# A change to a kernel

A Trainium2 kernel in raw Bass for eight cores. Each change is traced through the code before it is run; then its result is given, and at the end why.

## The inputs

From the reference program:

~~~python
D_MODEL = 1024
BATCH = 8
SEQ = 4096
DEPTH = 1
CHUNK = 64
EPS = 1e-6
POOL_WIDTH = D_MODEL
POOL_WINDOWS = (2, 4, 8, 16)
POOL_GROUPS = len(POOL_WINDOWS)
POOL_GROUP_DIM = POOL_WIDTH // POOL_GROUPS
GLA_HEADS = 4
GLA_KEY_DIM = D_MODEL // 2
GLA_VAL_DIM = D_MODEL
GLA_HEAD_K = GLA_KEY_DIM // GLA_HEADS
GLA_HEAD_V = GLA_VAL_DIM // GLA_HEADS
GLA_GATE_RANK = 16
GLA_GATE_NORMALIZER = 16.0
SPLITS = (
    POOL_WIDTH,
    POOL_WIDTH,
    GLA_KEY_DIM,
    GLA_KEY_DIM,
    GLA_VAL_DIM,
    GLA_VAL_DIM,
    GLA_GATE_RANK,
    D_MODEL,
    D_MODEL,
)
IN_WIDTH = sum(SPLITS)
SPLIT_POINTS = tuple(int(v) for v in np.cumsum(SPLITS)[:-1])
def setup_inputs(seed: int = 0) -> dict:
    key = jax.random.key(seed)
    ks = jax.random.split(key, 16)
    D = D_MODEL
    f32 = jnp.float32
    nrm = lambda k, shape, s: (jax.random.normal(k, shape, f32) * s)
    return {
        "x": nrm(ks[0], (BATCH, SEQ, D), 1.0),
        "c": nrm(ks[1], (BATCH, D), 1.0),
        "g_norm": 1.0 + nrm(ks[2], (DEPTH, D), 0.02),
        "w_ada": nrm(ks[3], (DEPTH, D, 3 * D), 0.5 * D ** -0.5),
        "b_ada": nrm(ks[4], (DEPTH, 3 * D), 0.02),
        "w_in": nrm(ks[5], (DEPTH, D, IN_WIDTH), D ** -0.5),
        "w_pool_group": nrm(ks[6], (DEPTH, POOL_GROUPS, POOL_GROUP_DIM, POOL_GROUP_DIM), POOL_GROUP_DIM ** -0.5),
        "pool_scale": 1.0 + nrm(ks[7], (DEPTH, POOL_WIDTH), 0.1),
        "w_alpha_up": nrm(ks[8], (DEPTH, GLA_GATE_RANK, GLA_KEY_DIM), GLA_GATE_RANK ** -0.5),
        "b_alpha": nrm(ks[9], (DEPTH, GLA_KEY_DIM), 0.1),
        "g_gla_head": 1.0 + nrm(ks[10], (DEPTH, GLA_HEAD_V), 0.02),
        "w_pool_out": nrm(ks[11], (DEPTH, POOL_WIDTH, D), POOL_WIDTH ** -0.5),
        "w_gla_out": nrm(ks[12], (DEPTH, GLA_VAL_DIM, D), GLA_VAL_DIM ** -0.5),
        "w_out": nrm(ks[13], (DEPTH, D, D), D ** -0.5),
        "g_final": 1.0 + nrm(ks[14], (D,), 0.02),
    }
~~~

## The kernel

This version passes the check below. Parts that the changes do not touch are left out, as marked.

~~~python
import math
from contextlib import ExitStack
import numpy as np
import concourse.bass as bass
import concourse.mybir as mybir
from concourse.bass_utils import run_bass_kernel_spmd
F32 = mybir.dt.float32
BF16 = mybir.dt.bfloat16
ALU = mybir.AluOpType
AF = mybir.ActivationFunctionType
_DTSIZE = {F32: 4, BF16: 2}
D = 1024
T = 512
NSUB = T // 128
# ... lines 15 to 22 stand in the diff
         "mgp0": ("w_in", 5136), "mgp1": ("w_in", 5648), "mgg0": ("w_in", 6160), "mgg1": ("w_in", 6672),
         "wpo0": ("w_pool_out", 0), "wpo1": ("w_pool_out", 512), "wgo0": ("w_gla_out", 0), "wgo1": ("w_gla_out", 512),
         "wo0": ("w_out", 0), "wo1": ("w_out", 512)}
AL_COL = 5120
# ... lines 27 to 46 stand in the diff
         "q": ("q", 0, 0), "k": ("k", 0, 0), "wo0": ("wo", 0, 0), "wo1": ("wo", 0, 0)}
FIRST.update({b + h: (b, 0, 4 * int(h)) for b in ("gg", "mgp", "wpo", "mgg", "wgo") for h in "01"})
BLAST = {"v0": ("v", 3), "v1": ("v", 3), "gg0": ("gg", 3), "gg1": ("gg", 7), "q": ("q", 3), "k": ("k", 3),
         "pv0": ("pv", 1), "pg0": ("pg", 1), "pv1": ("pv", 5), "pg1": ("pg", 5),
# ... lines 51 to 60 stand in the diff
class Arena:
    def __init__(self, t):
        self.t = t
        self.off = 0
    def alloc(self, nbytes):
        off = (self.off + 63) // 64 * 64
        self.off = off + nbytes
        return off
    def view(self, off, shape, dtype):
        nfree = 1
        for s in shape[1:]:
            nfree *= s
        nbytes = nfree * _DTSIZE[dtype]
        assert off % 4 == 0 and nbytes % 4 == 0
        ap = self.t[0:shape[0], off // 4:(off + nbytes) // 4]
        if dtype != F32:
            ap = ap.bitcast(dtype)
        if len(shape) == 3:
            ap = ap.rearrange("p (a b) -> p a b", b=shape[2])
        elif len(shape) == 4:
            ap = ap.rearrange("p (a b c) -> p a b c", b=shape[2], c=shape[3])
        return ap
    def new(self, shape, dtype):
        nfree = 1
        for s in shape[1:]:
            nfree *= s
        return self.view(self.alloc(nfree * _DTSIZE[dtype]), shape, dtype)
class Once:
    def __init__(self, e):
        self.e = e
        self.passed = {}
    def wait_ge(self, sem, val):
        if val <= 0 or self.passed.get(sem.name, 0) >= val:
            return
# ... lines 95 to 163 stand in the diff
        out.append(("wgo", 1, j))
        if j == 4:
            out.append(("XG", 2, 1))
    out += [("wo", 0, 0), ("wo", 0, 1), ("al", 2, 0), ("wo", 0, 2), ("up", 2, 0), ("wo", 0, 3), ("us", 2, 0)]
# ... lines 168 to 172 left out
def tile_steps(ti, NT):
# ... lines 174 to 201 left out
    fill = [("gg", j) for j in range(8)] + [("mgp", j) for j in range(4)] + [("wpo", j) for j in range(4)]
    fill += [("mgp", j) for j in range(4, 8)] + [("wpo", j) for j in range(4, 8)] + [("mgg", j) for j in range(8)]
    for f, (name, j) in enumerate(fill):
# ... lines 205 to 228 left out
        if f in (8, 12, 17, 19):
            out.append(("xr", ti, (8, 12, 17, 19).index(f)))
        if nxt and f == 29:
            out.append(("XG", ti + 1, 1))
    out += [("wgo", ti, j) for j in range(8)]
# ... lines 234 to 251 stand in the diff
    blocks = stream(NT)
    for m, (name, ti) in enumerate(blocks):
        if m < 6:
            step = ENTER[TURN[m]][0]
        else:
            kind, i = BLAST[blocks[m - 6][0]]
# ... lines 258 to 266 left out
def psum_turns(order):
    bank, before, number = {}, {}, {}
# ... lines 269 to 271 left out
    def take(kind, ti, i):
        nonlocal p
        nb = KIND[kind]
        count[kind] = count.get(kind, 0) + 1
# ... lines 276 to 281 stand in the diff
            if p + nb > 6:
                p = 0
            b0 = p
            p = (p + nb) % 6
        bank[(kind, ti, i)] = b0
        before[(kind, ti, i)] = [held[b] for b in range(b0, b0 + nb) if held[b] is not None]
        for b in range(b0, b0 + nb):
            held[b] = (kind, ti, i)
    for step, ti, i in order:
# ... lines 291 to 295 left out
        elif step == "S2":
            take("O", ti, i)
            take("dS", ti, i)
        elif step == "XP":
# ... lines 300 to 305 stand in the diff
        elif step in KIND:
            take(step, ti, i)
    return bank, before, number
def build_nc(NT):
    nc = bass.Bass("TRN2", target_bir_lowering=False)
    NTOK = NT * T
    dr = {}
    def din(name, shape):
        dr[name] = nc.dram_tensor(name, list(shape), F32, kind="ExternalInput").ap()
# ... lines 315 to 320 stand in the diff
    din("w_alpha_up", [128, 512])
    din("g_final", [D])
    y_out = nc.dram_tensor("y", [NTOK, D], F32, kind="ExternalOutput").ap()
# ... lines 324 to 326 left out
    bank, before, number = psum_turns(order)
    blocks = stream(NT)
    place = {b: m for m, b in enumerate(blocks)}
    landed, copied = {}, {}
    count = {}
    for name, home, _, _, _ in PAIR:
        count["d_in_" + home] = count.get("d_in_" + home, 0) + 16
        landed[name] = ("d_in_" + home, count["d_in_" + home])
    for st in order:
        for name in USE:
            if FIRST[name] == st:
                key = "d_keep_" + HOME[name]
                count[key] = count.get(key, 0) + 16
                copied[name] = (key, count[key])
    with ExitStack() as es:
        SB = es.enter_context(nc.sbuf_tensor("arena", [128, 53200], F32))
        PS = es.enter_context(nc.psum_tensor("ps", [128, 8 * 512], F32))
        A = Arena(SB)
        trimask = A.new([128, 128], BF16)
        ident = A.new([128, 128], BF16)
        identf = A.new([128, 128], F32)
        onesf = A.new([128, 128], F32)
        cmask = A.new([128, 512], BF16)
# ... lines 350 to 356 stand in the diff
        gfin_bc = A.new([128, D], F32)
        w_up = A.new([128, 512], BF16)
        wal = A.new([128, 8, 32], BF16)
# ... lines 360 to 370 left out
        hT = [A.new([128, 8, T], BF16) for _ in range(2)]
        alT = A.new([128, T], BF16)
        scs = [A.new([128, 4, 128], BF16) for _ in range(2)]
        offQ, offV, offY, offM, offYP = (A.alloc(n * 1024) for n in (12, 8, 8, 8, 8))
        offP = A.alloc(24 * 1024)
        offY1, offV1, offM1 = offP, offP + 8192, offP + 16384
        offYP1 = A.alloc(8 * 1024)
        offQ1 = A.alloc(12 * 1024)
# ... lines 379 to 388 left out
        offYo = A.alloc(16 * 1024)
# ... lines 390 to 395 left out
        geb, genb = gl, gcum
        hn = [A.view(offG + 2048 * i, [128, D], BF16) for i in range(4)]
        xch = [A.view(offG + 2048 * i, [128, T], F32) for i in range(4)]
# ... lines 399 to 421 stand in the diff
        def ps1(kind, ti, i, n=1):
            b = bank[(kind, ti, i)]
            return PS[:, b * 512:(b + n) * 512]
        def ps_bf(kind, ti, i, n=1):
            return ps1(kind, ti, i, n).bitcast(BF16)
# ... lines 427 to 434 left out
            if n < 8:
                return x_in[n], S["d_xs%d" % n], 16
            return xt[n % 2], S["d_x%d" % (n % 2)], 16 * ((n - 8) // 2 + 1)
# ... lines 438 to 446 stand in the diff
            w = Once(eng)
# ... lines 448 to 454 stand in the diff
                        w.wait_ge(S["e_" + k2], done(k2, t2, i2))
            def block_in(name, ti):
                sl, there = place_of(name, ti)
                if there:
                    w.wait_ge(S[there[0]], there[1])
                if ti < 2 and name in ("pv0", "pv1"):
                    w.wait_ge(S["e_FM"], 16 - 8 * int(name[2]))
                if ti < 2 and name in ("wgo0", "wgo1"):
                    w.wait_ge(S["w_sg"], 2 * int(name[3]) + 2)
                if ti < 2 and name in ("wo0", "wo1"):
                    w.wait_ge(S["w_so"], int(name[2]) + 1)
                return sl
            def columns(kind, ti, j, blk, rhs):
                sl = block_in(blk, ti)
                bank_free(kind, ti, j)
                pb = ps1(kind, ti, j)
                c0 = (j % 4) * 128
# ... lines 472 to 474 left out
            def rows(kind, ti, s, blk, lhs, ready=None):
                sl = [block_in(blk + "0", ti), block_in(blk + "1", ti)]
# ... lines 477 to 484 left out
                r.then_inc(S["m_" + kind], 1)
            for step, ti, i in order:
                n = ti * NSUB + i
                o = own(ti)
                hTt = hT[ti % 2]
                if step == "setup":
# ... lines 491 to 503 stand in the diff
                        bank_free("XPd", ti, 0)
                        bank_free("XPa", ti, 0)
                    for k in range(8):
                        pT = ps_bf("XPd" if k < 4 else "XPa", ti, 0, 2).rearrange("p (k t) -> p k t", t=T)
                        r = eng.transpose(out=pT[:, k % 4, i * 128:(i + 1) * 128], in_=hn[i][:, k * 128:(k + 1) * 128], identity=ident)
                    r.then_inc(S["m_XP"], 1)
                elif step == "al":
# ... lines 511 to 514 left out
                    for k in range(8):
                        c0 = 32 * (k % 4)
# ... lines 517 to 546 left out
                elif step == "kTp":
                    w.wait_ge(S["e_k"], done("k", ti, 3))
                    bank_free("kTp", ti, i)
                    pT = ps_bf("kTp", ti, i).rearrange("p (s h t) -> p s h t", h=4, t=128)
                    for s in range(2):
                        for h in range(4):
                            c0 = (2 * i + s) * 128
# ... lines 554 to 583 left out
                elif step == "oTp":
                    w.wait_ge(S["e_O"], n + 1)
                    bank_free("oTp", ti, i)
                    pT = ps_bf("oTp", ti, i).rearrange("p (k t) -> p k t", t=128)
# ... lines 588 to 606 left out
        def scalar(eng):
            w = Once(eng)
            junk_by = (S["x_sq"], 0)
            for step, ti, i in order:
                n = ti * NSUB + i
                o = own(ti)
                hTt = hT[ti % 2]
                if step == "setup":
                    w.wait_ge(S["d_cols"], 16)
                    eng.activation(out=sc_bf, in_=cols[:, 0:8], func=AF.Silu).then_inc(S["k_sc"], 1)
                elif step == "XA":
                    src, there, val = x_of(n)
                    w.wait_ge(there, val)
                    w.wait_ge(S["x_mean"], n - 1)
# ... lines 621 to 637 stand in the diff
                    eng.copy(out=alT, in_=ps1("al", ti, 0)).then_inc(S["e_al"], 1)
                elif step == "up":
                    w.wait_ge(S["k_nb"], 1)
# ... lines 641 to 643 left out
                    for h in range(4):
                        w.wait_ge(S["m_up"], done("up", ti, h))
                        eng.activation(out=gl[:, h, :], in_=ps1("up", ti, h), func=AF.Exp, scale=-1.0, bias=nb_alpha[:, h:h + 1]).then_inc(S["e_up"], 1)
                    w.wait_ge(S["e_up"], done("up", ti, 3))
                    eng.activation(out=gl, in_=gl, func=AF.Ln, scale=1.0, bias=1.0).then_inc(S["g_ln"], 1)
                elif step == "ux":
                    w.wait_ge(S["g_scan"], 4 * (ti + 1))
                    eng.activation(out=geb, in_=gcum, func=AF.Exp, scale=-1.0 / 16, bias=LNQ).then_inc(S["g_geb"], 1)
                    eng.activation(out=decay[ti % 2], in_=gcum[:, :, 127::128], func=AF.Exp, scale=-1.0 / 16).then_inc(S["g_dec"], 1)
                    w.wait_ge(S["g_dec"], ti + 1)
# ... lines 654 to 692 left out
                elif step == "pv":
                    g, cc = divmod(i, 2)
# ... lines 695 to 714 left out
        def vector(eng):
            w = Once(eng)
            adds = {"n": 0}
            for step, ti, i in order:
                n = ti * NSUB + i
                o = own(ti)
                hTt = hT[ti % 2]
                if step == "setup":
# ... lines 723 to 735 left out
                    eng.tensor_scalar(out=nb_alpha, in0=cols[:, 40:44], scalar1=-1.0, scalar2=None, op0=ALU.mult).then_inc(S["k_nb"], 1)
                    w.wait_ge(S["k_const"], 1)
                elif step == "XA" and ti < 2:
# ... lines 739 to 763 stand in the diff
                    eng.transpose(out=rst, in_=rsx[:, ti % 2, :]).then_inc(S["x_turn"], 1)
                elif step == "XG":
                    w.wait_ge(S["d_rb"], 16 * (ti - 1))
                    for k in range(4 * i, 4 * i + 4):
                        w.wait_ge(S["d_xc%d" % (k % 4)], 16 * (2 * (ti - 2) + k // 4 + 1))
                        eng.tensor_tensor(out=xch[k % 4], in0=xch[k % 4], in1=rs_b, op=ALU.mult).then_inc(S["x_mul"], 1)
                elif step == "us":
                    w.wait_ge(S["g_ln"], ti + 1)
                    w.wait_ge(S["k_tri"], 1)
                    for h in range(4):
                        eng.tensor_tensor_scan(out=gcum[:, h, :], data0=cmask, data1=gl[:, h, :], initial=0.0, op0=ALU.mult, op1=ALU.add).then_inc(S["g_scan"], 1)
                elif step == "FM":
                    sl = place_of("pv%d" % (1 - i // 2), 0)[0]
                    for kk in range(4):
                        w.wait_ge(S["m_FM"], 4 * i + kk + 1)
                        eng.tensor_copy(out=sl[:, 4 * (i % 2) + kk, :], in_=ps1("FM", 0, 4 * i + kk)).then_inc(S["e_FM"], 1)
# ... lines 780 to 788 left out
                elif step == "wso":
                    sl, there = place_of("wo%d" % i, 0)
# ... lines 791 to 873 left out
                    eng.tensor_tensor(out=mrg[o][:, i, :], in0=ps1("wpo", ti, i), in1=mrg[o][:, i, :], op=ALU.mult).then_inc(S["e_wpo"], 1)
                elif step == "wsg":
                    sl, there = place_of("wgo%d" % i, 0)
                    w.wait_ge(S[there[0]], there[1])
                    sl = sl.rearrange("p (k two) n -> p k two n", two=2)
# ... lines 879 to 887 left out
                    eng.tensor_tensor(out=tmpG[i % 2], in0=ps1("wgo", ti, i), in1=ypool[o][:, i, :], op=ALU.mult).then_inc(S["w_tmp"], 1)
# ... lines 889 to 894 left out
                    eng.tensor_tensor(out=yy, in0=ps1("wo", ti, i, 2), in1=yy, op=ALU.add).then_inc(S["e_wo"], 1)
# ... lines 896 to 900 left out
        def gpsimd(eng):
            w = Once(eng)
            for step, ti, i in order:
# ... lines 904 to 912 left out
                elif step == "load" and ti == 0:
                    name, key, _, used, kept = PAIR[i]
                    if used:
                        w.wait_ge(S["m_" + used[0]], done(*used))
# ... lines 917 to 923 stand in the diff
                        eng.tensor_copy(out=trimask, in_=ttf).then_inc(S["k_tri"], 1)
                        w.wait_ge(S["k_const"], 1)
                    if name == "pg0":
                        eng.dma_start(out=wal.rearrange("p k n -> p (k n)"), in_=dr["w_al"]).then_inc(S["d_wal"], 16)
                        eng.dma_start(out=w_up, in_=dr["w_alpha_up"]).then_inc(S["d_wup"], 16)
                        eng.dma_start(out=wpg.rearrange("p g k d -> p (g k d)"), in_=dr["w_pool_group"]).then_inc(S["d_wpg"], 16)
                elif step == "XA":
                    w.wait_ge(S["x_sq"], n + 1)
                    if ti < 2:
                        w.wait_ge(S["x_hn"], n - 1)
                        rs = stat[:, 2 + n % 2:3 + n % 2]
                    else:
                        w.wait_ge(S["k_const"], 1)
                        w.wait_ge(S["x_turn"], ti - 3)
                        rs = rsx[:, ti % 2, i:i + 1]
                    eng.tensor_scalar(out=rs, in0=stat[:, n % 2:n % 2 + 1], scalar1=1.0 / D, scalar2=EPS, op0=ALU.mult, op1=ALU.add).then_inc(S["x_mean"], 1)
                    w.wait_ge(S["x_mean"], n + 1)
                    eng.tensor_tensor(out=rs, in0=rs, in1=mhalf[:, 0:1], op=ALU.pow).then_inc(S["x_rs"], 1)
# ... lines 942 to 974 left out
        def sync(eng):
            w = Once(eng)
            def keep_block(name):
                sl, there = place_of(name, 0)
# ... lines 979 to 986 left out
                eng.dma_start(out=scr[USE.index(name)], in_=sl.rearrange("p k n -> p (k n)")).then_inc(S[copied[name][0]], 16)
            for step, ti, i in order:
                n = ti * NSUB + i
                if step == "setup":
                    eng.dma_start(out=cols[:, 0:54], in_=dr["cols"]).then_inc(S["d_cols"], 16)
                elif step == "XL":
                    r0 = ti * T + i * 128
                    if n >= 10:
# ... lines 995 to 1003 stand in the diff
                    w.wait_ge(S["x_turn"], ti - 1)
                    w.wait_ge(S["d_rb"], 16 * (ti - 3))
                    rows_ = rscr[ti % 2].rearrange("(s q) -> s q", q=128)
                    for b in range(4):
                        eng.dma_start(out=rows_[:, 32 * b:32 * b + 32], in_=rst[32 * b:32 * b + 4, :]).then_inc(S["d_rw"], 16)
                elif step == "XB":
                    w.wait_ge(S["d_rw"], 64 * (ti - 1))
                    w.wait_ge(S["x_mul"], 8 * (ti - 2))
                    eng.dma_start(out=rs_b, in_=rscr[ti % 2:ti % 2 + 1, :].to_broadcast([128, T])).then_inc(S["d_rb"], 16)
                elif step == "XT":
                    if i < 4:
                        w.wait_ge(S["e_q"], done("q", ti - 1, 3))
# ... lines 1016 to 1022 stand in the diff
                    w.wait_ge(S["d_xr%d" % i], 16 * ti)
                    if ti == 0:
                        w.wait_ge(S["m_v"], done("v", 1, 3))
                        w.wait_ge(S[copied["v%d" % (i // 2)][0]], copied["v%d" % (i // 2)][1])
                    elif ti == 1:
                        if i < 2:
                            w.wait_ge(S["m_wgo"], done("wgo", 0, 7))
                        else:
                            w.wait_ge(S["m_dS"], done("dS", 0, 3))
                    else:
                        w.wait_ge(S["d_y%d" % i], 16 * (ti - 1))
                    eng.dma_start(out=(yo1 if ti == 1 else yo)[i], in_=dr["x"][r0:r0 + 128, :]).then_inc(S["d_xr%d" % i], 16)
                elif step == "ys":
                    r0 = ti * T + i * 128
                    w.wait_ge(S["f_out"], n + 1)
                    src, key = (yo1[i], "d_yp%d" % i) if ti == 1 else (yo[i], "d_y%d" % i)
                    eng.dma_start(out=y_out[r0:r0 + 128, :], in_=src).then_inc(S[key], 16)
                elif step == "load" and ti == 1:
                    name, t2 = blocks[i]
# ... lines 1042 to 1046 left out
                    else:
                        before_, t3 = blocks[i - 6]
                        kind, j = BLAST[before_]
                        w.wait_ge(S["m_" + kind], done(kind, t3, j))
                    w.wait_ge(S[copied[name][0]], copied[name][1])
                    sl, there = place_of(name, t2)
# ... lines 1053 to 1059 left out
        with nc.Block() as block:
            @block.tensor
            def _(eng):
                tensor(eng)
            @block.scalar
            def _(eng):
                scalar(eng)
            @block.vector
            def _(eng):
                vector(eng)
            @block.gpsimd
            def _(eng):
                gpsimd(eng)
            @block.sync
            def _(eng):
# ... lines 1075 to 1078 left out
    if NT not in _NC_CACHE:
        _NC_CACHE[NT] = build_nc(NT)
    return _NC_CACHE[NT]
def make_in_maps(inputs, NT, cores):
    f = lambda a: np.ascontiguousarray(np.asarray(a, dtype=np.float32))
    w = {nm: np.asarray(inputs[nm][0], dtype=np.float32) for nm in ("w_ada", "w_in", "w_pool_out", "w_gla_out", "w_out")}
    blk = []
    for name, (src, c0) in BLOCK.items():
        b = w[src][:, c0:c0 + 512]
        if name in ("pvT0", "pvT1"):
            blk.append(b.T.reshape(4, 128, D).transpose(1, 0, 2).reshape(128, 4096))
# ... lines 1090 to 1099 stand in the diff
    for b in cores:
        m = dict(shared)
        m["x"] = f(inputs["x"][b, :NT * T])
        m["xT"] = f(m["x"].reshape(NT, T, 8, 128).transpose(0, 3, 2, 1).reshape(NT, 128, 8 * T))
# ... lines 1104 to 1108 left out
def kernel(**inputs):
    NT = 4096 // T
# ... lines 1111 to 1115 left out
~~~

## The check

Each version is built for the chip and then run in the instruction-level simulator with its race detector on. The run must end, and the outputs must be finite and agree with the reference within bounds. A version can fail by a data race, a semaphore race, a deadlock, NaN or inf, wrong values, a read of memory that it has not written, or a refusal by the build. The simulator fills memory that was never written with NaN and refuses most reads of bytes that still belong to an earlier tile.

## Change 1, to the kernel above

~~~diff
--- before.py
+++ after.py
@@ -15,8 +15,7 @@
 NSLOT = 6
 EPS = 1e-6
 LNQ = math.log(128.0 ** -0.5)
-BLOCK = {"scl0": ("w_ada", 1024), "scl1": ("w_ada", 1536), "shf0": ("w_ada", 0), "shf1": ("w_ada", 512),
-         "gat0": ("w_ada", 2048), "gat1": ("w_ada", 2560),
+BLOCK = {"gat0": ("w_ada", 2048), "gat1": ("w_ada", 2560),
          "pvT0": ("w_in", 0), "pg0": ("w_in", 1024), "pvT1": ("w_in", 512), "pg1": ("w_in", 1536),
          "q": ("w_in", 2048), "k": ("w_in", 2560), "v0": ("w_in", 3072), "v1": ("w_in", 3584),
          "gg0": ("w_in", 4096), "gg1": ("w_in", 4608),
@@ -27,20 +26,18 @@
 NAMES = list(BLOCK)
 USE = ["pg1", "pv1", "pg0", "pv0", "q", "k", "v0", "v1", "gg0", "gg1", "mgp0", "wpo0", "mgp1", "wpo1",
        "mgg0", "mgg1", "wgo0", "wgo1", "wo0", "wo1"]
-PAIR = [("scl0", "s0", ("setup", 0, 0), None, None), ("scl1", "s1", ("setup", 0, 0), None, None),
-        ("shf0", "s2", ("setup", 0, 0), None, None), ("shf1", "s3", ("setup", 0, 0), None, None),
-        ("pg1", "s0", ("ada", 0, 0), ("ada", 0, 0), None), ("pg0", "s1", ("ada", 0, 1), ("ada", 0, 1), None),
-        ("pvT1", "vt0", ("ada", 0, 1), None, None), ("pvT0", "q0", ("ada", 0, 1), None, None),
-        ("v0", "yoA", ("ada", 0, 1), None, None), ("v1", "yoB", ("ada", 0, 1), None, None),
-        ("gat0", "y0", ("ada", 0, 1), None, None), ("gat1", "m0", ("ada", 0, 1), None, None),
-        ("q", "s0", ("pg", 1, 5), ("pg", 1, 5), "pg1"), ("k", "s1", ("pg", 1, 1), ("pg", 1, 1), "pg0"),
-        ("gg0", "s2", ("pv", 1, 5), ("pv", 1, 5), "pv1"), ("gg1", "s3", ("pv", 1, 1), ("pv", 1, 1), "pv0"),
-        ("mgp0", "s0", ("q", 1, 3), ("q", 1, 3), "q"), ("wpo0", "s1", ("k", 1, 3), ("k", 1, 3), "k"),
+PAIR = [("pg1", "s0", ("setup", 0, 0), None, None), ("pg0", "s1", ("ada", 0, 5), ("ada", 0, 5), None),
+        ("pvT1", "vt0", ("ada", 0, 5), None, None), ("pvT0", "q0", ("ada", 0, 5), None, None),
+        ("v0", "yoA", ("ada", 0, 5), None, None), ("v1", "yoB", ("ada", 0, 5), None, None),
+        ("gg0", "s0", ("pg", 1, 5), ("pg", 1, 5), "pg1"), ("gg1", "s1", ("pg", 1, 1), ("pg", 1, 1), "pg0"),
+        ("gat0", "q1", ("FM", 0, 3), ("FM", 0, 15), None), ("gat1", "m0", ("FM", 0, 3), ("FM", 0, 15), None),
+        ("q", "s2", ("pv", 1, 5), ("pv", 1, 5), "pv1"), ("k", "s3", ("pv", 1, 1), ("pv", 1, 1), "pv0"),
+        ("mgp0", "s0", ("gg", 1, 3), ("gg", 1, 3), "gg0"), ("wpo0", "s2", ("q", 1, 3), ("q", 1, 3), "q"),
+        ("mgp1", "s3", ("k", 1, 3), ("k", 1, 3), "k"), ("wpo1", "s1", ("gg", 1, 7), ("gg", 1, 7), "gg1"),
         ("wo0", "vt0", ("S2", 0, 3), ("dS", 0, 3), None),
-        ("mgp1", "s2", ("gg", 1, 3), ("gg", 1, 3), "gg0"), ("wpo1", "s3", ("gg", 1, 7), ("gg", 1, 7), "gg1"),
-        ("mgg0", "s0", ("mgp", 1, 3), ("mgp", 1, 3), "mgp0"), ("mgg1", "s1", ("wpo", 1, 3), ("wpo", 1, 3), "wpo0"),
-        ("wgo0", "s2", ("mgp", 1, 7), ("mgp", 1, 7), "mgp1"), ("wo1", "vt1", ("S2", 1, 3), ("dS", 1, 3), None),
-        ("wgo1", "s3", ("wpo", 1, 7), ("wpo", 1, 7), "wpo1")]
+        ("mgg0", "s0", ("mgp", 1, 3), ("mgp", 1, 3), "mgp0"), ("mgg1", "s2", ("wpo", 1, 3), ("wpo", 1, 3), "wpo0"),
+        ("wgo0", "s3", ("mgp", 1, 7), ("mgp", 1, 7), "mgp1"), ("wgo1", "s1", ("wpo", 1, 7), ("wpo", 1, 7), "wpo1"),
+        ("wo1", "vt1", ("S2", 1, 3), ("dS", 1, 3), None)]
 HOME = {name: home for name, home, _, _, _ in PAIR}
 HOME.update({"pv1": "s2", "pv0": "s3"})
 FIRST = {"pv1": ("pv", 0, 6), "pv0": ("pv", 0, 2), "pg1": ("pg", 0, 6), "pg0": ("pg", 0, 2), "v0": ("v", 0, 0), "v1": ("v", 0, 0),
@@ -51,10 +48,11 @@
          "mgp0": ("mgp", 3), "wpo0": ("wpo", 3), "mgp1": ("mgp", 7), "wpo1": ("wpo", 7),
          "mgg0": ("mgg", 3), "wgo0": ("wgo", 3), "mgg1": ("mgg", 7), "wgo1": ("wgo", 7),
          "wo0": ("wo", 3), "wo1": ("wo", 3)}
-TURN = (5, 0, 1, 4, 2, 3)
+TURN = (5, 0, 2, 4, 3, 1)
 ENTER = {5: (("S2", 1, 3), ("m", "dS", 1, 3), None), 0: (("mgg", 1, 3), ("m", "mgg", 1, 3), "mgg0"),
-         1: (("mgg", 1, 7), ("m", "mgg", 1, 7), "mgg1"), 4: (("wgo", 1, 7), ("e", "wgo", 1, 7), None),
-         2: (("wgo", 1, 3), ("m", "wgo", 1, 3), "wgo0"), 3: (("wgo", 1, 7), ("m", "wgo", 1, 7), "wgo1")}
+         2: (("mgg", 1, 7), ("m", "mgg", 1, 7), "mgg1"), 4: (("wgo", 1, 7), ("e", "wgo", 1, 7), None),
+         3: (("wgo", 1, 3), ("m", "wgo", 1, 3), "wgo0"), 1: (("wgo", 1, 7), ("m", "wgo", 1, 7), "wgo1")}
+EARLY = [(0, 6), (0, 7), (0, 4), (0, 5), (1, 6), (1, 7)]
 POOL = [6, 7, 4, 5, 2, 3, 0, 1]
 KIND = {"ada": 0, "al": 1, "up": 1, "v": 2, "gg": 1, "q": 1, "k": 1, "sc": 1, "O": 2, "dS": 2, "pv": 1, "pg": 1,
         "mgp": 1, "wpo": 1, "mgg": 1, "wgo": 1, "wo": 2, "XPd": 2, "XPa": 2, "kTp": 1, "oTp": 1, "FM": 1, "gb": 2}
@@ -95,69 +93,65 @@
         self.passed[sem.name] = val
         self.e.wait_ge(sem, val)
 def pair_steps():
-    out = []
-    for m, j in enumerate(POOL):
-        out.append(("pg", 0, j))
-        if 3 <= m < 7:
-            out.append(("XA", 1, m - 3))
-    out += [("al", 0, 0)] + [("XP", 1, s) for s in range(NSUB)] + [("XF", 1, 0), ("FM", 0, 0), ("up", 0, 0)]
-    out += [("pg", 1, 6), ("FM", 0, 1), ("pg", 1, 7), ("FM", 0, 2), ("pg", 1, 4), ("FM", 0, 3), ("us", 0, 0), ("pg", 1, 5)]
-    out += [("pv", 0, 6), ("ux", 0, 0), ("pv", 0, 7), ("pg", 1, 2), ("pg", 1, 3), ("pv", 0, 4), ("pv", 0, 5), ("pg", 1, 0), ("pg", 1, 1)]
-    out += [("pv", 0, j) for j in POOL[4:]]
-    for s in range(NSUB):
-        out += [("v", 0, s), ("pv", 1, POOL[2 * s]), ("pv", 1, POOL[2 * s + 1])]
-    out += [("ada", 0, 4), ("ada", 0, 5), ("gcol", 0, 0)]
-    out += [("q", 0, h) for h in range(4)] + [("k", 0, h) for h in range(4)]
-    out += [("v", 1, 0), ("al", 1, 0), ("kTp", 0, 0), ("kTp", 0, 1), ("v", 1, 1), ("up", 1, 0), ("v", 1, 2), ("us", 1, 0), ("v", 1, 3), ("ux", 1, 0)]
-    out += [("q", 1, h) for h in range(4)] + [("k", 1, 0), ("k", 1, 1), ("S1", 0, 0), ("k", 1, 2), ("k", 1, 3)]
-    fill = [("gg", ti, j) for ti in range(2) for j in range(8)]
+    out = [("pg",) + e for e in EARLY] + [("pg", 1, 4), ("pg", 1, 5), ("pg", 0, 2), ("pg", 0, 3), ("pg", 0, 0), ("pg", 0, 1), ("al", 0, 0)]
+    out += [("pg", 1, 2), ("pg", 1, 3), ("up", 0, 0), ("pg", 1, 0), ("pg", 1, 1), ("us", 0, 0), ("FM", 0, 0), ("ux", 0, 0)]
+    out += [("FM", 0, n) for n in range(1, 4)]
+    more = [[], [("v", 0, 0)], [("v", 0, 1)], [("v", 0, 2)], [("v", 0, 3)], [("gg", 0, 0), ("gg", 0, 1)], [("gg", 0, 2), ("gg", 0, 3)],
+            [("gg", 0, j) for j in range(4, 8)]]
+    for n in range(8):
+        out += [("pv", n // 4, POOL[2 * (n % 4)]), ("pv", n // 4, POOL[2 * (n % 4) + 1])] + more[n]
+    out += [("q", 0, h) for h in range(4)] + [("v", 1, 0), ("v", 1, 1)] + [("k", 0, h) for h in range(4)]
+    out += [("v", 1, 2), ("kTp", 0, 0), ("kTp", 0, 1), ("al", 1, 0), ("ada", 0, 8), ("ada", 0, 9), ("gcol", 0, 0), ("up", 1, 0), ("v", 1, 3), ("us", 1, 0)]
+    out += [("S1", 0, 0), ("gg", 1, 0), ("ux", 1, 0)] + [("gg", 1, j) for j in range(1, 4)]
+    out += [("q", 1, h) for h in range(4)] + [("k", 1, h) for h in range(4)]
+    fill = [("gg", 1, j) for j in range(4, 8)]
     for half in range(2):
         for ti in range(2):
             fill += [("mgp", ti, 4 * half + j) for j in range(4)] + [("wpo", ti, 4 * half + j) for j in range(4)]
     fill += [("mgg", ti, j) for ti in range(2) for j in range(8)]
     for f, st in enumerate(fill):
-        if f % 7 == 0 and f < 56:
-            n = f // 7
+        if f % 6 == 0 and f < 48:
+            n = f // 6
             out.append(("S2", n // 4, n % 4))
             if n < 7:
                 out.append(("S1", (n + 1) // 4, (n + 1) % 4))
         out.append(st)
         if f == 1:
             out += [("kTp", 1, 0), ("kTp", 1, 1)]
-        if f % 7 == 2 and f < 56:
-            out.append(("on", f // 28, f // 7 % 4))
-        if f == 8:
-            out += [("oTp", 0, 0), ("yg", 0, 0)]
-        if f % 7 == 5 and 7 < f < 56:
-            out += [("oTp", f // 28, f // 7 % 4), ("yg", f // 28, f // 7 % 4)]
-        if f == 24:
+        if f % 6 == 2 and f < 48:
+            out.append(("on", f // 24, f // 6 % 4))
+        if f % 6 == 5 and f < 48:
+            out += [("oTp", f // 24, f // 6 % 4), ("yg", f // 24, f // 6 % 4)]
+        if f == 16:
             out.append(("gdg", 0, 0))
-        if f == 27:
+        if f == 20:
             out.append(("gb", 0, 0))
-        if f == 53:
-            out.append(("wso", 0, 0))
-        if f in (30, 34, 38, 42):
-            out.append(("xr", 0, (f - 30) // 4))
-        if f in (38, 40):
-            out.append(("XL", 2, (f - 38) // 2))
-        if f in (44, 47, 51, 54):
-            s = (44, 47, 51, 54).index(f)
+        if f in (28, 31, 34, 40):
+            out.append(("xr", 0, (28, 31, 34, 40).index(f)))
+        if f in (27, 29):
+            out.append(("XL", 2, (f - 27) // 2))
+        if f in (33, 35, 39, 41):
+            s = (33, 35, 39, 41).index(f)
             out.append(("XA", 2, s))
             if s < 2:
                 out.append(("XL", 2, s + 2))
-        if f == 55:
+        if f == 38:
+            out += [("XT", 2, k) for k in range(4)]
+        if f == 43:
             out.append(("XW", 2, 0))
+        if f == 45:
+            out.append(("wso", 0, 0))
+        if f == 47:
+            out.append(("XB", 2, 0))
+        if f == 48:
+            out.append(("wsg", 0, 0))
         if f == 50:
-            out += [("XT", 2, k) for k in range(4)]
-        if f == 60:
-            out.append(("wsg", 0, 0))
-        if f == 62:
-            out += [("wso", 0, 1), ("wsg", 0, 1)]
+            out.append(("wsg", 0, 1))
     for j in range(8):
         out.append(("wgo", 0, j))
-        if j == 0:
-            out.append(("XB", 2, 0))
-        if j == 6:
+        if j == 1:
+            out.append(("wso", 0, 1))
+        if j == 5:
             out += [("XG", 2, 0)] + [("XT", 2, k) for k in range(4, 8)]
     out += [("xr", 1, s) for s in range(NSUB)]
     for j in range(8):
@@ -234,18 +228,23 @@
     if nxt:
         out += [("al", ti + 1, 0), ("wo", ti, 0), ("up", ti + 1, 0), ("wo", ti, 1), ("wo", ti, 2), ("us", ti + 1, 0), ("wo", ti, 3), ("ux", ti + 1, 0)]
     else:
-        out += [("wo", ti, s) for s in range(NSUB)]
+        out += [("wo", ti, 0), ("wo", ti, 1), ("fin", ti, 0), ("ys", ti, 0), ("wo", ti, 2), ("fin", ti, 1), ("ys", ti, 1), ("wo", ti, 3)]
     return out
 def steps(NT):
     out = [("setup", 0, 0)] + [("XL", ti, s) for ti in range(2) for s in range(NSUB)]
-    for s in range(NSUB):
-        out += [("XA", 0, s), ("XP", 0, s)]
-    out += [("ada", 0, j) for j in range(4)] + [("mod", 0, 0), ("XF", 0, 0)]
+    for ti in range(2):
+        for s in range(NSUB):
+            out += [("XA", ti, s), ("XP", ti, s)]
+        out.append(("XR", ti, 0))
+    out += [("AL", 0, j) for j in range(8)] + [("AC", 0, 0), ("ada", 0, 0)]
+    for j in range(8):
+        if j < 7:
+            out += [("AC", 0, j + 1), ("ada", 0, j + 1)]
+        out += [("mod", 0, j), ("XF", 0, j), ("pgk", 0, j)]
     out += pair_steps()
     for ti in range(2, NT):
         out += tile_steps(ti, NT)
-    for s in range(NSUB):
-        out += [("fin", NT - 1, s), ("ys", NT - 1, s)]
+    out += [("fin", NT - 1, 2), ("ys", NT - 1, 2), ("fin", NT - 1, 3), ("ys", NT - 1, 3)]
     behind = {}
     for n, (_, _, step, _, _) in enumerate(PAIR):
         behind.setdefault(step, []).append(("load", 0, n))
@@ -276,6 +275,8 @@
         number[(kind, ti, i)] = count[kind]
         if kind == "O":
             b0 = 6
+        elif kind == "wo" and i % 2:
+            b0 = 6
         elif kind == "ada":
             b0, nb = 7, 1
         else:
@@ -300,6 +301,12 @@
             if i == 0:
                 take("XPd", ti, 0)
                 take("XPa", ti, 0)
+        elif step == "pgk":
+            if i == 0:
+                for t2, j in EARLY:
+                    take("pg", t2, j)
+        elif step == "pg" and (ti, i) in EARLY:
+            pass
         elif step == "FM":
             for k in range(4):
                 take("FM", 0, 4 * i + k)
@@ -315,6 +322,7 @@
     din("x", [NTOK, D])
     din("xT", [NT, 128, 8 * T])
     din("cols", [128, 54])
+    din("w_mod", [8, 128, 2048])
     din("w_blk", [len(NAMES), 128, 4096])
     din("w_al", [128, 256])
     din("w_pool_group", [128, 2048])
@@ -350,7 +358,7 @@
         mhalf = A.new([128, 16], F32)
         cols = A.new([128, 56], F32)
         g1_col = A.new([128, 8], F32)
-        shift_col = A.new([128, 8], F32)
+        mod = A.new([128, 16], F32)
         gate_col = A.new([128, 8], F32)
         nb_alpha = A.new([128, 4], F32)
         sc_bf = A.new([128, 8], BF16)
@@ -399,23 +407,26 @@
         gate_bc = A.view(offQ, [128, D], F32)
         tmpG = [A.view(offG + 8192 + 2048 * i, [128, T], F32) for i in range(2)]
         on = [A.view(offG + 12288 + 2048 * i, [128, D], BF16) for i in range(2)]
-        slots = [A.new([128, 8, 512], BF16) for _ in range(4)]
+        offSlot = A.alloc(32 * 1024)
+        slots = [A.view(offSlot + 8192 * i, [128, 8, 512], BF16) for i in range(4)]
         slots += [A.view(o, [128, 8, 512], BF16) for o in (offYP1, offQ1)]
         home = {"s%d" % i: slots[i] for i in range(4)}
         home.update({key: A.view(o, [128, 8, 512], BF16) for key, o in
-                     (("vt0", offV), ("vt1", offV1), ("q0", offQ), ("yoA", offYo), ("yoB", offYo + 8192), ("y0", offY), ("m0", offM))})
+                     (("vt0", offV), ("vt1", offV1), ("q0", offQ), ("q1", offQ1), ("yoA", offYo), ("yoB", offYo + 8192), ("m0", offM))})
         assert A.off <= 53200 * 4, A.off
         tz, ttf = (A.view(offG + 13312 + 512 * i, [128, 128], F32) for i in range(2))
         diag = A.view(offG + 8192, [128, 8, 128], F32)
+        adaf = [A.view(o, [128, 8, 256], F32) for o in (offSlot + 16384, offSlot + 24576, offYP, offM)]
+        adab = [A.view(o, [128, 8, 256], BF16) for o in (offY, offY + 4096, offYP1, offYP1 + 4096)]
         wT = [A.view(o, [128, 4, D], BF16) for o in (offQ, offV)]
         wpg = A.view(offQ1 + 4096, [128, 4, 2, 256], BF16)
         names = ["m_" + k for k in KIND] + ["e_" + k for k in KIND]
         names += ["d_cols", "d_wup", "d_wal", "d_wpg", "d_gfin", "d_x0", "d_x1"] + ["d_xs%d" % n for n in range(8)]
-        names += ["d_xc%d" % k for k in range(4)] + ["d_rw", "d_rb"]
+        names += ["d_ad%d" % k for k in range(4)] + ["d_xc%d" % k for k in range(4)] + ["d_rw", "d_rb"]
         names += ["d_xr%d" % s for s in range(4)] + ["d_y%d" % s for s in range(4)] + ["d_yp%d" % s for s in range(4)]
-        names += ["d_in_" + key for key in home] + ["d_keep_" + key for key in home if key not in ("q0", "y0", "m0")] + ["d_w%d" % i for i in range(NSLOT)]
+        names += ["d_in_" + key for key in home] + ["d_keep_" + key for key in home if key not in ("q0", "q1", "m0")] + ["d_w%d" % i for i in range(NSLOT)]
         names += ["k_zero", "k_ident", "k_tri", "k_fill", "k_const", "k_sc", "k_nb", "k_g1", "k_mod", "k_diag"]
-        names += ["m_XP", "x_sq", "x_mean", "x_rs", "x_hn", "x_hT", "x_hTa", "x_mul", "x_turn", "g_ln", "g_scan", "g_geb", "g_dec", "g_done", "s_bf",
+        names += ["m_XP", "x_raw", "x_rawa", "k_cast", "k_casta", "x_sq", "x_mean", "x_rs", "x_hn", "x_hT", "x_hTa", "x_mul", "x_turn", "g_ln", "g_scan", "g_geb", "g_dec", "g_done", "s_bf",
                   "o_sq", "o_mean", "o_rs", "o_yg", "p_old", "p_hist", "p_add", "p_comb", "p_fix", "p_out", "w_tmp", "w_sg", "w_so",
                   "f_sq", "f_mean", "f_rs", "f_out"]
         S = {n: es.enter_context(nc.semaphore(n)) for n in names}
@@ -438,9 +449,8 @@
         def own(ti):
             return 1 if ti == 1 else 0
         def tile_in(w, ti):
-            if ti < 2:
-                w.wait_ge(S["x_hT"], 4 * (ti + 1))
-                w.wait_ge(S["x_hTa"], 4 * (ti + 1))
+            if ti == 0:
+                w.wait_ge(S["x_hT"], 8)
             else:
                 w.wait_ge(S["x_hTa"], 8 * ti)
         def tensor(eng):
@@ -448,7 +458,7 @@
             def bank_free(kind, ti, i):
                 for k2, t2, i2 in before[(kind, ti, i)]:
                     if k2 in ("XPd", "XPa"):
-                        w.wait_ge(S["x_hT" if k2 == "XPd" else "x_hTa"], 4 * (t2 + 1))
+                        w.wait_ge(S["x_raw" if k2 == "XPd" else "x_rawa"], t2 + 1)
                     elif k2 == "oTp":
                         w.wait_ge(S["o_yg"], done(k2, t2, i2))
                     else:
@@ -491,13 +501,30 @@
                     w.wait_ge(S["k_tri"], 1)
                 elif step == "ada":
                     w.wait_ge(S["k_sc"], 1)
-                    sl = block_in(("scl0", "scl1", "shf0", "shf1", "gat0", "gat1")[i], 0)
                     pa = ps1("ada", 0, i)
-                    for cc in range(4):
+                    if i < 8:
+                        w.wait_ge(S["k_cast"], i + 1)
+                        w.wait_ge(S["k_casta"], i + 1)
+                        sl, n0, c0 = adab[i % 4], 2, 2 * i
+                    else:
+                        sl, n0, c0 = block_in("gat%d" % (i - 8), 0), 4, 4 * (i - 4)
+                    for cc in range(n0):
                         for k in range(8):
-                            r = eng.matmul(pa[:, 4 * i + cc:4 * i + cc + 1], lhsT=sl[:, k, cc * 128:(cc + 1) * 128], rhs=sc_bf[:, k:k + 1],
+                            r = eng.matmul(pa[:, c0 + cc:c0 + cc + 1], lhsT=sl[:, k, cc * 128:(cc + 1) * 128], rhs=sc_bf[:, k:k + 1],
                                            start=(k == 0), stop=(k == 7))
                     r.then_inc(S["m_ada"], 1)
+                elif step == "pgk":
+                    sl = block_in("pg1", 0)
+                    w.wait_ge(S["x_hT"], i + 1)
+                    w.wait_ge(S["x_hTa"], i + 1)
+                    for t2, j in EARLY:
+                        if i == 0:
+                            bank_free("pg", t2, j)
+                        r = eng.matmul(ps1("pg", t2, j), lhsT=sl[:, i, (j % 4) * 128:(j % 4 + 1) * 128], rhs=hT[t2][:, i, :], start=(i == 0), stop=(i == 7))
+                        if i == 7:
+                            r.then_inc(S["m_pg"], 1)
+                elif step == "pg" and (ti, i) in EARLY:
+                    pass
                 elif step == "XP":
                     w.wait_ge(S["x_hn"], n + 1)
                     if i == 0:
@@ -621,17 +648,23 @@
                     w.wait_ge(*junk_by)
                     junk_by = (S["x_sq"], n + 1)
                     eng.activation(out=junk, in_=src, func=AF.Square, accum_out=stat[:, n % 2:n % 2 + 1]).then_inc(S["x_sq"], 1)
+                elif step == "XR":
+                    w.wait_ge(S["m_XP"], 4 * (ti + 1))
+                    eng.copy(out=hTt[:, 4:8, :].rearrange("p k t -> p (k t)"), in_=ps_bf("XPa", ti, 0, 2)).then_inc(S["x_rawa"], 1)
+                elif step == "AC":
+                    w.wait_ge(S["d_ad%d" % (i % 4)], 16 * (i // 4 + 1))
+                    w.wait_ge(S["m_ada"], i - 3)
+                    eng.copy(out=adab[i % 4][:, :, 128:256], in_=adaf[i % 4][:, :, 128:256]).then_inc(S["k_casta"], 1)
                 elif step == "XF":
-                    w.wait_ge(S["m_XP"], 4 * (ti + 1))
-                    w.wait_ge(S["k_mod"], 2)
-                    pT = ps_bf("XPa", ti, 0, 2).rearrange("p (k t) -> p k t", t=T)
-                    for k in range(4, 8):
-                        r = eng.activation(out=hTt[:, k, :], in_=pT[:, k - 4, :], func=AF.Identity, scale=g1_col[:, k:k + 1], bias=shift_col[:, k:k + 1])
-                        r.then_inc(S["x_hTa"], 1)
+                    w.wait_ge(S["k_mod"], i + 1)
+                    w.wait_ge(S["x_raw"], 2)
+                    w.wait_ge(S["x_rawa"], 2)
+                    eng.activation(out=hT[1][:, i, :], in_=hT[1][:, i, :], func=AF.Identity, scale=g1_col[:, i:i + 1],
+                                   bias=mod[:, 2 * i + 1:2 * i + 2]).then_inc(S["x_hTa"], 1)
                 elif step == "XG":
                     for k in range(4 * i, 4 * i + 4):
                         w.wait_ge(S["x_mul"], 8 * (ti - 2) + k + 1)
-                        r = eng.activation(out=hTt[:, k, :], in_=xch[k % 4], func=AF.Identity, scale=g1_col[:, k:k + 1], bias=shift_col[:, k:k + 1])
+                        r = eng.activation(out=hTt[:, k, :], in_=xch[k % 4], func=AF.Identity, scale=g1_col[:, k:k + 1], bias=mod[:, 2 * k + 1:2 * k + 2])
                         r.then_inc(S["x_hTa"], 1)
                 elif step == "al":
                     w.wait_ge(S["m_al"], ti + 1)
@@ -739,25 +772,30 @@
                     w.wait_ge(S["x_rs"], n + 1)
                     w.wait_ge(S["m_XP"], 4 * ti)
                     eng.tensor_scalar(out=hn[i], in0=x_of(n)[0], scalar1=stat[:, 2 + n % 2:3 + n % 2], scalar2=None, op0=ALU.mult).then_inc(S["x_hn"], 1)
+                elif step == "XR":
+                    w.wait_ge(S["m_XP"], 4 * (ti + 1))
+                    eng.tensor_copy(out=hTt[:, 0:4, :].rearrange("p k t -> p (k t)"), in_=ps_bf("XPd", ti, 0, 2)).then_inc(S["x_raw"], 1)
+                elif step == "AC":
+                    w.wait_ge(S["d_ad%d" % (i % 4)], 16 * (i // 4 + 1))
+                    w.wait_ge(S["m_ada"], i - 3)
+                    eng.tensor_copy(out=adab[i % 4][:, :, 0:128], in_=adaf[i % 4][:, :, 0:128]).then_inc(S["k_cast"], 1)
                 elif step == "mod":
-                    w.wait_ge(S["m_ada"], 4)
-                    pa = ps1("ada", 0, 0)
-                    eng.tensor_tensor(out=g1_col, in0=pa[:, 0:8], in1=cols[:, 16:24], op=ALU.add).then_inc(S["k_g1"], 1)
-                    eng.tensor_tensor(out=shift_col, in0=pa[:, 8:16], in1=cols[:, 24:32], op=ALU.add).then_inc(S["k_mod"], 1)
-                    w.wait_ge(S["k_g1"], 1)
-                    eng.scalar_tensor_tensor(out=g1_col, in0=g1_col, scalar=1.0, in1=cols[:, 8:16], op0=ALU.add, op1=ALU.mult).then_inc(S["k_mod"], 1)
-                    w.wait_ge(S["k_mod"], 2)
+                    w.wait_ge(S["m_ada"], i + 1)
+                    bias = cols[:, 16:32].rearrange("p (two j) -> p j two", two=2)
+                    eng.tensor_tensor(out=mod[:, 2 * i:2 * i + 2], in0=ps1("ada", 0, 0)[:, 2 * i:2 * i + 2], in1=bias[:, i, :], op=ALU.add).then_inc(S["k_g1"], 1)
+                    w.wait_ge(S["k_g1"], i + 1)
+                    eng.scalar_tensor_tensor(out=g1_col[:, i:i + 1], in0=mod[:, 2 * i:2 * i + 1], scalar=1.0, in1=cols[:, 8 + i:9 + i],
+                                             op0=ALU.add, op1=ALU.mult).then_inc(S["k_mod"], 1)
+                elif step == "XF":
+                    w.wait_ge(S["k_mod"], i + 1)
+                    w.wait_ge(S["x_raw"], 2)
+                    w.wait_ge(S["x_rawa"], 1)
+                    eng.tensor_scalar(out=hT[0][:, i, :], in0=hT[0][:, i, :], scalar1=g1_col[:, i:i + 1], scalar2=mod[:, 2 * i + 1:2 * i + 2],
+                                      op0=ALU.mult, op1=ALU.add).then_inc(S["x_hT"], 1)
                 elif step == "gcol":
-                    w.wait_ge(S["m_ada"], 6)
-                    eng.tensor_tensor(out=gate_col, in0=ps1("ada", 0, 0)[:, 16:24], in1=cols[:, 46:54], op=ALU.add).then_inc(S["e_ada"], 6)
-                    w.wait_ge(S["e_ada"], 6)
-                elif step == "XF":
-                    w.wait_ge(S["m_XP"], 4 * (ti + 1))
-                    pT = ps_bf("XPd", ti, 0, 2).rearrange("p (k t) -> p k t", t=T)
-                    for k in range(4):
-                        r = eng.tensor_scalar(out=hTt[:, k, :], in0=pT[:, k, :], scalar1=g1_col[:, k:k + 1], scalar2=shift_col[:, k:k + 1],
-                                              op0=ALU.mult, op1=ALU.add)
-                        r.then_inc(S["x_hT"], 1)
+                    w.wait_ge(S["m_ada"], 10)
+                    eng.tensor_tensor(out=gate_col, in0=ps1("ada", 0, 0)[:, 16:24], in1=cols[:, 46:54], op=ALU.add).then_inc(S["e_ada"], 10)
+                    w.wait_ge(S["e_ada"], 10)
                 elif step == "XW":
                     w.wait_ge(S["x_rs"], 4 * (ti + 1))
                     w.wait_ge(S["d_rw"], 64 * (ti - 2))
@@ -917,7 +955,7 @@
                     if kept:
                         w.wait_ge(S[copied[kept][0]], copied[kept][1])
                     eng.dma_start(out=home[key].rearrange("p k n -> p (k n)"), in_=dr["w_blk"][NAMES.index(name)]).then_inc(S[landed[name][0]], 16)
-                    if name == "shf1":
+                    if name == "pg1":
                         w.wait_ge(S["k_fill"], 3)
                         w.wait_ge(S["k_ident"], 1)
                         eng.tensor_copy(out=ident, in_=identf)
@@ -995,9 +1033,6 @@
                         w.wait_ge(S["x_sq"], n - 1)
                     elif n >= 8:
                         w.wait_ge(S["x_hn"], n - 1)
-                    elif ti == 1:
-                        for name in ("scl0", "scl1", "shf0", "shf1"):
-                            w.wait_ge(S[landed[name][0]], landed[name][1])
                     dst, there, _ = x_of(n)
                     eng.dma_start(out=dst, in_=dr["x"][r0:r0 + 128, :]).then_inc(there, 16)
                 elif step == "XW":
@@ -1016,7 +1051,11 @@
                     else:
                         w.wait_ge(S["x_hTa"], 8 * (ti - 1) + i - 3)
                     eng.dma_start(out=xch[i % 4], in_=dr["xT"][ti, :, i * T:(i + 1) * T]).then_inc(S["d_xc%d" % (i % 4)], 16)
-                elif step == "XF" and ti == 1:
+                elif step == "AL":
+                    w.wait_ge(S["k_cast"], i - 3)
+                    w.wait_ge(S["k_casta"], i - 3)
+                    eng.dma_start(out=adaf[i % 4].rearrange("p k n -> p (k n)"), in_=dr["w_mod"][i]).then_inc(S["d_ad%d" % (i % 4)], 16)
+                elif step == "FM" and i == 0:
                     eng.dma_start(out=gfin_bc, in_=dr["g_final"].rearrange("(o n) -> o n", o=1).to_broadcast([128, D])).then_inc(S["d_gfin"], 16)
                 elif step == "xr":
                     r0 = ti * T + i * 128
@@ -1090,10 +1129,11 @@
         else:
             blk.append(b.reshape(8, 128, 512).transpose(1, 0, 2).reshape(128, 4096))
     as_cols = lambda a: np.asarray(a, dtype=np.float32).reshape(-1, 128).T
+    ada = w["w_ada"][:, :2 * D].reshape(8, 128, 2, 8, 128)
     pad16 = lambda a, axis: np.concatenate([a, np.zeros_like(a)], axis=axis)
     b_ada = inputs["b_ada"][0]
     shared = dict(
-        w_blk=f(np.stack(blk)), w_al=f(pad16(w["w_in"][:, AL_COL:AL_COL + 16].reshape(8, 128, 16).transpose(1, 0, 2), 2).reshape(128, 256)),
+        w_blk=f(np.stack(blk)), w_mod=f(ada[:, :, ::-1].transpose(3, 1, 0, 2, 4).reshape(8, 128, 2048)), w_al=f(pad16(w["w_in"][:, AL_COL:AL_COL + 16].reshape(8, 128, 16).transpose(1, 0, 2), 2).reshape(128, 256)),
         w_pool_group=f(np.asarray(inputs["w_pool_group"][0]).reshape(4, 2, 128, 256).transpose(2, 0, 1, 3).reshape(128, 2048)),
         w_alpha_up=f(np.tile(pad16(np.asarray(inputs["w_alpha_up"][0], dtype=np.float32), 0), (4, 1))), g_final=f(inputs["g_final"]))
     maps = []
~~~

### Trace

1. Hunks in order.
- `BLOCK`, `PAIR`: the scale and shift blocks leave `w_blk`; homes s0 to s3 are re-dealt; gat0 goes to q1, gat1 stays in m0.
- `TURN`, `ENTER`: stream slots are re-dealt. `EARLY` names six pg groups.
- `pair_steps`, `tile_steps`, `steps`: new order; XR, AL, AC, ada 0..7, mod 0..7, XF 0..7 and pgk 0..7 at the start; fin moves into the last tile.
- `psum_turns`: odd wo takes banks 6 and 7; `EARLY` groups are taken at pgk 0.
- `w_mod`, `mod` (replaces `shift_col`), `adaf`, `adab`, `offSlot`; new semaphores x_raw, x_rawa, k_cast, k_casta, d_ad0..3.
- `tile_in`, `bank_free`, tensor, scalar, vector, gpsimd and sync bodies follow; the host packs `w_mod`.

2. Host layout of `w_mod`. `reshape(8, 128, 2, 8, 128)` has axes (k, p, shift/scale, j, c). After `[:, :, ::-1]` scale is first; `transpose(3, 1, 0, 2, 4)` gives (j, p, k, two, c), so `[8,128,2048]`. In `adaf` `[128,8,256]`, columns 0..127 are scale and 128..255 shift. ada i writes columns 2i (scale) and 2i+1 (shift). `bias` views cols 16..31 as (two, j), so `bias[:, i, :]` is scale bias 16+i and shift bias 24+i, matching the old cols 16:24 and 24:32. Values agree.

3. Staging buffers. AL 0..3 load adaf 0..3 with wait values -3..0, which `Once` skips. AL 4 waits `k_cast` 1 and `k_casta` 1, so both halves of adaf[0] have been read. AC 4 waits `d_ad0` 32 and `m_ada` 1, so adab[0] has been consumed; AC 7 waits `m_ada` 4. ada i waits both casts at i+1. Sizes: adaf is 8*256*4 = 8192 bytes, adab 4096; two adab fill offY and two fill offYP1. No overlap inside this set.

4. Do these regions hold x at that time? The lines that place `x_in` are left out, so an overlap with offYP or offYP1 cannot be ruled in or out. The old gat0 and gat1 loads into offY and offM waited on nothing, so those two were free at the start. No finding rests on this.

5. XP banks. XPd 0 takes 0-1, XPa 0 takes 2-3, XPd 1 takes 4-5, XPa 1 wraps to 0-1 with `before` = XPd 0, closed by `x_raw` >= 1. The `EARLY` groups take 2,3,4,5,0,1; their `before` entries are XPa 0, XPd 1 and XPa 1, closed by `x_raw` and `x_rawa` up to 2. Each group has its own bank, so start at i = 0 clears only its own bits, and eight interleaved k-steps accumulate properly.

6. pg numbers. `EARLY` gets 1..6 and `m_pg` rises in that order at i = 7. (1,4) and (1,5) are 7 and 8, so the gg0 reload of s0 waits 8, covering all eight users of pg1. gg1 into s1 waits the sixteenth, (1,1). Both also wait for the kept copy.

7. XF. Vector scales hT[0] after `k_mod` i+1, `x_raw` 2 and `x_rawa` 1; scalar scales hT[1] after `x_raw` 2 and `x_rawa` 2. pgk i waits both at i+1. Later, ti = 0 waits `x_hT` 8, ti = 1 waits `x_hTa` 8, ti = 2 waits 16. These counts match.

8. Bank 7 now. `elif kind == "ada": b0, nb = 7, 1` puts every ada in one bank. The old mod waited `m_ada` 4 after all four early ada steps, so nothing wrote while vector read. The new order is AC 0, ada 0, AC 1, ada 1, mod 0, XF 0, pgk 0, AC 2, ada 2, mod 1, and so on.
- Tensor: ada 0, ada 1, pgk 0, ada 2. ada 1 waits `k_cast` 2 and `k_casta` 2 only; the ada branch never calls `bank_free`.
- Vector: AC 0, AC 1, then mod 0 with `w.wait_ge(S["m_ada"], i + 1)`, which is `m_ada` 1, and a read of bank 7 columns 0:2.

Does anything hold ada 1 until mod 0 has read? The first tensor wait that depends on mod 0 is `x_hT` 1 in pgk 0, after ada 1 in the tensor queue. `k_cast` 2 comes from AC 1, before mod 0 in the vector queue. So it does not.
Does anything hold mod 0 until ada 1 is done? It needs 1 of `m_ada`, and ada 1 supplies the second. So it does not either.

9. A middle trip: mod 3 waits `m_ada` 4 and reads columns 6:8; ada 4 waits `k_cast` 5, raised by AC 4 just ahead of mod 3, and writes columns 8 and 9. When AC 4 ends and the scalar half is ready, both are released together. The last trip, j = 7, is clean: ada 8 stands behind pgk 7 in the tensor queue, and pgk 7 waits `x_hT` 8, which XF 7 raises after mod 7. Seven of eight trips are unordered.

10. The columns are disjoint, so the values survive in a byte-by-byte view. The Trainium skill, on the PSUM page, states that a TensorE write and a VectorE read of the same bank and quadrant at once raise a collision even at disjoint columns, and that colliding reads return wrong data. ada writes all 128 partitions and mod reads all 128, so every quadrant is shared. Each start matmul also clears the bits of the whole bank; no open group suffers, since one column finishes before the next starts.

11. Other places.
- `gcol` waits `m_ada` 10 and raises `e_ada` by 10; O (0,0), which takes banks 6-7, waits e_ada 10. Closed.
- gat0 in q1 covers wpg at offQ1+4096, but its load waits `m_FM` 16, after every use of wpg in FM. Its reader ada 8 precedes ("q",1,0) in the tensor order.
- gat1 over adaf[3]: that load also follows `m_FM` 16, hence all casts.
- FM writes s2 and s3, which are adaf[0] and adaf[1]; the FM matmuls follow ada 7, which waited every cast.
- Odd wo in banks 6-7 waits O through `held` and `bank_free`, and the next O waits wo the same way.
- Names: d_in_q1 exists, y0 is gone from both lists, and no `USE` block lives in q1 or m0.

12. Deadlock? Sync stalls at AL 4 until AC 0, which needs only AL 0. Tensor's ada j+1 needs AC j+1, which follows mod j-1 on vector, and that needs ada j-1. No cycle appears.

13. Ranking. The only fault on printed lines is the read of bank 7 by mod j beside the writes of ada j+1, for j = 0..6, with no wait either way and release at about the same time. The remaining doubt is whether disjoint columns of one bank are reported. Otherwise the order, counts and layouts hold. A PSUM bank conflict is the expected first failure, so a data race.

Verdict before the run: it fails with a data race (chance of passing: 30 in 100).

### Result

The version failed with a data race.

~~~text
PsumBankConflict: PSUM bank conflict (core 0): PE WRITE(ps) and the earlier DVE READ(ps) both use PSUM bank 7, partitions 0-31, and nothing orders them: the earlier instruction is DVE instruction #48 and engine PE is only synchronized with DVE instructions through #47.
Prior Instruction I-9252 : DVE TensorTensor out=[dt.float32@arena_set+736:[[53200, 128], [1, 2]]] in=[dt.float32@ps_set+3584:[[4096, 128], [1, 2]], dt.float32@arena_set+672:[[53200, 128], [8, 2]]] op=AluOpType.add  update:S[k_g1]++1
Current Instruction I-141 :  PE Matmult out=[dt.float32@ps_set+3586:[[4096, 128], [1, 1]]] in=[dt.bfloat16@arena_set+1568:[[106400, 128], [1, 1]], dt.bfloat16@arena_set+36448:[[106400, 128], [1, 128]]] start_tensor_calc=True stop_tensor_calc=False tile_size=(128, 128) tile_position=(0, 0) 
~~~

## Trying a fix

Step 8 found this fault: the PE write at ps offset 3586, bank 7 column 2, is `ada` 1; DVE #48, reading offset 3584, is `mod` 0. PE is synchronized only through #47. Each early `ada` i needs `k_g1` at i before it writes.

~~~diff
--- before.py
+++ after.py
@@ -506,4 +506,5 @@
                         w.wait_ge(S["k_cast"], i + 1)
                         w.wait_ge(S["k_casta"], i + 1)
+                        w.wait_ge(S["k_g1"], i)
                         sl, n0, c0 = adab[i % 4], 2, 2 * i
                     else:
~~~

`k_g1` reaches i when `mod` i-1 has read bank 7, and `mod` i still waits for `ada` i, so reads and writes alternate; `ada` 8 already follows `x_hT` 8. No cycle appears: `mod` i-1 needs only `ada` i-1 and casts queued earlier. Wait 0 is skipped. The remaining risk is a second fault in the reordered pair steps or in the left-out placement of `x_in`, which the first conflict may have hidden. Chance of passing: 66 in 100.

The patched version passed the check.

The run confirms that the `k_g1` wait removes the reported conflict and that no second fault shows in the check; the patched version was not run on a chip. It cures the fault and gives up the overlap of early `ada` matmuls with the previous `mod` read. The forecast's "needs only `ada` i-1 and casts queued earlier" is false: `mod` i-1 also stands behind `XF` i-2 on the vector queue for i of 2 or more. That step needs no `ada` i, so still no cycle appears.

## Why change 1 failed

The deciding rule, in the message and on the Trainium skill's PSUM page, goes by bank and quadrant, not by address. In the kernel before the change mod waited for `m_ada` 4, and ada 4 came long after the first pg steps, which need the `x_hT` that follows mod.

On a chip. That page measures TensorE writes against VectorE reads colliding on trn2 even at disjoint columns, with wrong data read. A chip is exposed whenever the two overlap; not run.

The trace in hindsight. Step 8 decided it, and step 10 gave the right rule. Step 4 is false at "waited on nothing": the old gat loads had no wait of their own, but stood on the Pool queue behind pg1 and pg0, whose loads waited for `m_ada` 1 and 2, so "free at the start" does not follow. Step 9 is false at "both are released together": ada 4 also stands behind the six matmuls of pgk 2 on PE; the pair is still unordered. Step 12 is false at "needs only AL 0": AC 0 also stands behind the XA and XR steps on the vector and scalar queues; on the printed lines none of those waits for an AL, AC or ada step, so still no cycle appears. The result settles step 13's doubt: disjoint columns of one bank are reported. Step 11 rested on left-out lines for the FM uses of wpg and the wo `bank_free`. No second fault was named, and the patched version showed none in the check.

To carry over. When a change interleaves the matmuls of a PSUM bank with another engine's reads of earlier results, find for each read and each write that share a 32-partition quadrant of that bank the wait that puts one after the other, even when the columns differ.
